# A change to a kernel

A Trainium2 kernel in raw Bass. Each change is traced through the code before it is run; then its result is given, and at the end why.

## The inputs

From the reference program:

~~~python
D_MODEL = 1024
BATCH = 1
SEQ = 256
DEPTH = 2
N_MIXERS = 2
N_POOL_LAYERS = (DEPTH + 1) // 2
N_MOBA_LAYERS = DEPTH // 2
POOL_WINDOWS = (2, 4, 8, 16)
N_POOL_GROUPS = len(POOL_WINDOWS)
POOL_GROUP_DIM = D_MODEL // N_POOL_GROUPS
N_HEADS = 16
HEAD_DIM = D_MODEL // N_HEADS
MOBA_BLOCK = 256
MOBA_TOPK = 3
Q_CHUNK = 32
N_EXPERT_GROUPS = 4
EXPERTS_PER_GROUP = 8
N_EXPERTS = N_EXPERT_GROUPS * EXPERTS_PER_GROUP
EXPERT_TOPK = 2
D_EXPERT = D_MODEL // 4
RMS_EPS = 1e-6
kernel_name = "hybrid_pool_moba_hmoe_adaln"
_drawn_inputs = setup_inputs
def setup_inputs(seed: int = 0) -> dict:
    key = jax.random.key(seed)
    ks = jax.random.split(key, 20)
    D, F, E, G = D_MODEL, D_EXPERT, N_EXPERTS, N_EXPERT_GROUPS
    nrm = lambda k, shape, s: jax.random.normal(k, shape, jnp.float32) * s
    return {
        "x": nrm(ks[0], (BATCH, SEQ, D), 1.0),
        "c": nrm(ks[1], (BATCH, D), 1.0),
        "ada_w": nrm(ks[2], (DEPTH, D, 6 * D), D ** -0.5),
        "ada_b": nrm(ks[3], (DEPTH, 6 * D), 0.02),
        "norm_mix_g": 1.0 + nrm(ks[4], (DEPTH, D), 0.05),
        "norm_ffn_g": 1.0 + nrm(ks[5], (DEPTH, D), 0.05),
        "pool_w": nrm(ks[6], (N_POOL_LAYERS, N_POOL_GROUPS, POOL_GROUP_DIM, POOL_GROUP_DIM), POOL_GROUP_DIM ** -0.5),
        "pool_scale": 1.0 + nrm(ks[7], (N_POOL_LAYERS, D), 0.1),
        "w_qkv": nrm(ks[8], (N_MOBA_LAYERS, D, 3 * D), D ** -0.5),
        "w_o": nrm(ks[9], (N_MOBA_LAYERS, D, D), D ** -0.5),
        "router_group_w": nrm(ks[10], (DEPTH, D, G), D ** -0.5),
        "router_expert_w": nrm(ks[11], (DEPTH, D, E), D ** -0.5),
        "exp_w_gate": nrm(ks[12], (DEPTH, E, D, F), D ** -0.5),
        "exp_w_up": nrm(ks[13], (DEPTH, E, D, F), D ** -0.5),
        "exp_w_down": nrm(ks[14], (DEPTH, E, F, D), F ** -0.5),
        "final_norm_g": 1.0 + nrm(ks[15], (D,), 0.05),
    }
def setup_inputs(seed=0):
    import zlib
    import numpy as np
    out = dict(_drawn_inputs(seed))
    spreads = {}
    factors = {}
    for name, (base, spread) in spreads.items():
        noise = np.random.default_rng([zlib.crc32(name.encode()), seed]).standard_normal(out[name].shape)
        drawn = base * np.exp(spread * noise) if base else spread * noise
        out[name] = __import__('jax').numpy.asarray(drawn.astype(out[name].dtype))
    for name, factor in factors.items():
        out[name] = (out[name] * factor).astype(out[name].dtype)
    return out
~~~

## The kernel

This version passes the check below. Parts that the changes do not touch are left out, as marked.

~~~python
from contextlib import ExitStack
import numpy as np
import concourse.bass as bass
from concourse import mybir
P = 128
SEQ, D, F, E = 256, 1024, 256, 32
NG, EPG, TOPK = 4, 8, 2
NH, DH = 16, 64
T = SEQ // P
KC = D // P
NSLOT = SEQ * TOPK
SB = NSLOT // P
CAP = 64
PAD = NSLOT + CAP
MAXOVF = NSLOT // CAP - 1
NL = NG + E
R = 4
STAGES = (20, 24, 28)
SLOT = 3 * D * F // P
# ... lines 20 to 29 left out
AX = mybir.AxisListType.X
ADA_AT = [(0, 0), (1, 0), (2, 0), (0, 1), (1, 1), (2, 1), (3, 1), (0, 2),
          (1, 10), (2, 10), (3, 10), (2, 11), (3, 11), (2, 12), (3, 12), (2, 13)]
POOL_AT = (3, 0)
QKV_AT = [(0, 11), (1, 11), (0, 12), (1, 12)]
WO_AT = [(3, 13), (2, 14)]
def exp_at(L, e):
    if L == 0:
        return (1 + e) % R, (9 + e) // R
    return (0, 1, 3, 2)[e % R], (13, 13, 14, 15)[e % R] + e // R
# ... lines 40 to 80 left out
def program(nc, x, c, ada_w, ada_b, norm_mix_g, norm_ffn_g, pool_w, pool_scale, w_qkv, w_o,
# ... lines 82 to 84 left out
    with ctx:
        def sb(name, shape, dt=F32):
            return ctx.enter_context(nc.sbuf_tensor(name, shape, dt))
        sems = {}
        def S(*name):
            key = "_".join(map(str, name))
            if key not in sems:
                sems[key] = ctx.enter_context(nc.semaphore(key))
            return sems[key]
# ... lines 94 to 116 left out
        ring = sb("ring", [P, R, SLOT])
# ... lines 118 to 124 left out
        reg_h = sb("reg_h", [P, T * D])
        reg_a = sb("reg_a", [P, KC * PAD])
        reg_b = sb("reg_b", [P, KC * PAD])
        reg_c = sb("reg_c", [P, 15 * P])
# ... lines 129 to 133 left out
        pickw = keep[:, T * NSLOT:2 * T * NSLOT].rearrange("p (t s) -> p t s", t=T)
# ... lines 135 to 139 left out
        hS = reg_a[:, :].rearrange("p (k s) -> p k s", k=KC)
        yS = [keep[:, 0:D], keep[:, D:2 * D], reg_h[:, 0:D], reg_h[:, D:2 * D]]
        yT = reg_b[:, :].rearrange("p (m s) -> p m s", m=KC)
        pwT = reg_c[:, 0:SB * SEQ].rearrange("p (s q) -> p s q", s=SB)
        Lsb = reg_c[:, 1536:1536 + SEQ]
# ... lines 145 to 149 left out
        sc = [[reg_c[:, 3 * P * (2 * b + a):3 * P * (2 * b + a + 1)] for a in range(2)] for b in range(2)]
        ss = sb("ss", [P, T])
        ssp = sb("ssp", [P, 2, T, 2])
        eps = sb("eps", [P, 1])
        spare = sb("spare", [P, 1])
        rt = sb("rt", [P, 5, T])
        rs = sb("rs", [P, 5, T])
        nmx = sb("nmx", [P, 2, 2, T])
        psm = sb("psm", [P, 2, 2, T])
        prc = sb("prc", [P, 2, 2, T])
        xe = sb("xe", [P, 2, KC, CAP])
        sil = reg_c[:, 1024:1280].rearrange("p (b f) -> p b f", b=2)
        he = reg_c[:, 1280:1536].rearrange("p (b f) -> p b f", b=2)
        heT = sb("heT", [P, 2, 2 * CAP])
        ye = sb("ye", [P, 2, D // 2])
# ... lines 165 to 167 left out
        def scratch(shape):
            n = int(np.prod(shape[1:]))
            ap = ye[0:shape[0], :, :].rearrange("p b d -> p (b d)")[:, taken[0]:taken[0] + n]
            taken[0] += n
            assert taken[0] <= 2 * (D // 2)
            if len(shape) == 3:
                return ap.rearrange("p (a b) -> p a b", a=shape[1])
            return ap.rearrange("p (a b c) -> p a b c", a=shape[1], b=shape[2]) if len(shape) == 4 else ap
        lg = scratch([P, T, NG + E])
        gm = scratch([P, T, 1])
        gd = scratch([P, T, NG])
        gsum = scratch([P, T, 1])
        geq = scratch([P, T, NG])
        goh = scratch([P, T, NG])
        prod = scratch([P, T, NG, EPG])
        se = [scratch([P, T, EPG]) for i in range(2)]
        emx = [scratch([P, T, 1]) for i in range(2)]
        eeq = scratch([P, T, EPG])
        ecm = scratch([P, T, 1])
        eoh = [scratch([P, T, EPG]) for i in range(2)]
        ed = scratch([P, T, 1])
        eden = scratch([P, T, 1])
# ... lines 190 to 211 stand in the diff
            return ring[:, s, 0:2048].rearrange("p (k f) -> p k f", k=KC)
        def up_w(s):
            return ring[:, s, 2048:4096].rearrange("p (k f) -> p k f", k=KC)
        def down_w(s):
            return ring[:, s, 4096:6144].rearrange("p (j d) -> p j d", j=2)
        def cols_w(s, n):
            return ring[:, s, 0:KC * n].rearrange("p (k n) -> p k n", k=KC)
        def qkv_w(s):
            return ring[:, s, :].rearrange("p (k g n) -> p k g n", k=KC, g=3)
# ... lines 221 to 229 left out
        def full_at(turn):
            return 16 * (turn + 1)
        def wait_item(eng, at):
            s, turn = at
            eng.wait_ge(S("ring_first", s), full_at(turn))
            eng.wait_ge(S("ring_mid", s), full_at(turn))
            eng.wait_ge(S("ring_last", s), full_at(turn))
        def acc_done(a, b):
            return (S("acc_act"), 2 * ADA_PE.index(a) + b + 1) if a in ADA_PE else (S("acc_dve"), ADA_DVE.index(a) + 1)
        def flag(eng, L, s):
            n = 2 * MAXOVF + 1 + s
            return eng.value_load(ov_i[0:1, L, n:n + 1], min_val=0, max_val=1)
# ... lines 242 to 258 left out
        def _(sp):
            def split3(at, dst, src, cuts):
                s, turn = at
                if turn:
                    sp.wait_ge(S("ring_free", s), turn)
                for (a, b), name in zip(cuts, ("ring_first", "ring_mid", "ring_last")):
# ... lines 265 to 269 left out
            def qkv(j):
                s, turn = QKV_AT[j]
                sp.wait_ge(S("ring_free", s), turn)
# ... lines 273 to 276 left out
            def expert(L, e, s, freed):
                sp.wait_ge(S("ring_free", s), freed)
                gsrc, usrc, dsrc = gate_d[L], up_d[L], down_d[L]
                sp.dma_start(ring[:, s, 0:2048], gsrc[bass.ds(e, 1), :, :].rearrange("a p n -> (a p) n"))\
                    .then_inc(S("ring_first", s), 16)
                sp.dma_start(ring[:, s, 2048:4096], usrc[bass.ds(e, 1), :, :].rearrange("a p n -> (a p) n"))\
                    .then_inc(S("ring_mid", s), 16)
                sp.dma_start(down_w(s), dsrc[bass.ds(e, 1), :, :, :].rearrange("a p j d -> (a p) j d"))\
                    .then_inc(S("ring_last", s), 16)
            def experts(L, e0, e1):
                with sp.Fori(0, (e1 - e0) // R) as i:
                    for u in range(R):
                        s, turn = exp_at(L, e0 + u)
                        expert(L, e0 + i * R + u, s, turn + i)
# ... lines 291 to 303 left out
            experts(0, 0, E)
# ... lines 305 to 320 left out
            experts(1, 0, E)
            for t in range(T):
                for b in range(2):
                    sp.wait_ge(S("result_ready"), 2 * t + b + 1)
                    cols = slice(b * 512, b * 512 + 512)
                    sp.dma_start(out_d[:, t, cols], result[:, t, cols]).then_inc(S("stored"), 16)
            sp.wait_ge(S("stored"), 16 * 2 * T)
        @block.gpsimd
        def _(pool):
# ... lines 330 to 348 stand in the diff
                with pool.If(n_ovf > 0):
                    with pool.Fori(0, n_ovf) as i:
                        off = pool.value_load(ov_i[0:1, L, bass.ds(i + MAXOVF, 1)], min_val=0, max_val=NSLOT)
                        pool.wait_ge(S("ovf_pe", L), i * 3 + 1)
                        nc.gpsimd.tensor_copy(xe[:, 0, :, :], hS[:, :, bass.ds(off, CAP)]).then_inc(S("ovf_xe", L), 1)
        @block.tensor
        def _(pe):
            def mm(o_, l_, r_, start, stop):
                return nc.tensor.matmul(o_, l_, r_, start=start, stop=stop)
            def part(a):
                s, turn = ADA_AT[a]
# ... lines 360 to 362 left out
                for kk in range(2):
                    if kk == 0:
                        pe.wait_ge(S("ring_first", s), full_at(turn))
                    else:
                        pe.wait_ge(S("ring_mid", s), full_at(turn))
                        pe.wait_ge(S("ring_last", s), full_at(turn))
                    for b, (lo, hi) in enumerate(((0, 512), (512, AC))):
                        for g in range(4):
                            k = 4 * kk + g
                            last = mm(bank[part_bank[a][b]][32 * g:32 * g + 32, 0:hi - lo],
# ... lines 373 to 375 left out
            def blocks(a, dst):
                one = quarter if a in ADA_PE else ones[:, 0:1]
                for j in range(NB):
                    if j in (0, 4):
                        pe.wait_ge(*acc_done(a, j // 4))
                    last = mm(dst[:, j:j + 1], acc[:, a % 2, j * P:(j + 1) * P], one, True, True)
                return last
            def cols(a):
                blocks(a, cols_at(a)).then_inc(S("cols_full"), 1)
            def strided(a, dst):
                one = quarter if a in ADA_PE else ones[:, 0:1]
                pe.wait_ge(*acc_done(a, 1))
                def turned(lo, hi, p0, which):
                    src = acc[:, a % 2, lo:hi].rearrange("p (q k) -> p k q", k=KC)
                    n = (hi - lo) // KC
                    for k in range(KC):
                        at = which * KC + k
                        last = mm(dst[p0:p0 + n, at:at + 1], src[:, k, :], one, True, True)
# ... lines 394 to 400 left out
            def squares(L, k):
                pe.wait_ge(S("sq_ready"), L * KC + k + 1)
                mm(bank[6][64 + 32 * (k % 2):96 + 32 * (k % 2), 0:SEQ], ones[:, 0:32], sqT[:, k, :], k < 2, k >= KC - 2)\
                    .then_inc(S("sums"), 1)
            def logits(L, k):
                return mm(bank[6][0:64, 0:SEQ], rwA[:, k, :], xT[:, k, :], k == 0, k == KC - 1)
            def route(L):
                pe.wait_ge(S("L_kept"), L + 1)
                for t in range(T):
                    last = mm(lg_at(t, NL + 1), Lsb[:, t * P:(t + 1) * P], pull, True, True)
# ... lines 411 to 417 left out
                if L == 0:
# ... lines 419 to 421 left out
                    part(7)
                pe.wait_ge(S("mask_ready"), L + 1)
                for t in range(T):
                    mm(bank[5][:, 0:E], ones[:, :], mask[:, t, :], t == 0, t == T - 1)
# ... lines 426 to 431 stand in the diff
                pe.wait_ge(S("pick_ready"), L * T + T)
                for k in range(KC):
                    if k >= 4:
                        pe.wait_ge(S("hS_ready"), L * KC + k - 3)
# ... lines 436 to 443 stand in the diff
                        for t in range(T):
                            last = nc.tensor.transpose(bank[6 + b][:, s * SEQ + t * P:s * SEQ + (t + 1) * P],
                                                       pickw[:, t, (2 * b + s) * P:(2 * b + s + 1) * P], ident)
                    last.then_inc(S("pwT_full"), 1)
            def hidden(dst, w, b):
                for k in range(KC):
                    for j in range(2):
                        last = mm(dst[j * CAP:(j + 1) * CAP, :], xe[:, b, k, :], w(k, j), k == 0, k == KC - 1)
# ... lines 452 to 454 left out
            def down(dst, wd, b):
                for j in range(2):
                    for half in range(2):
                        last = mm(dst[half * CAP:(half + 1) * CAP, :], heT[:, b, j * CAP:(j + 1) * CAP],
                                  wd[:, j, :].rearrange("p (c h q) -> p h c q", c=4, h=2)[:, half, :, :],
                                  j == 0, j == 1)
                return last
            def turn_ye(dst, b):
# ... lines 463 to 477 stand in the diff
                pe.wait_ge(S("dn_free", L), e + 1)
                pe.wait_ge(S("ring_last", s), fill)
                down(bank[2 + b], down_w(s), b).then_inc(S("dn_ready", L), 1)
            def turn_last(L, e, b):
                pe.wait_ge(S("ye_ready", L), e)
                turn_ye(bank[2 + b], b).then_inc(S("ye_turned", L), 1)
            def experts(L, e0, e1):
                with pe.Fori(0, (e1 - e0) // R) as i:
                    for u in range(R):
                        s, turn = exp_at(L, e0 + u)
# ... lines 488 to 494 stand in the diff
                pe.sem_inc(S("ovf_pe", L), 1)
                w = reg_h[:, :].rearrange("p (k j f) -> p k j f", k=KC, j=2)
                wd = reg_h[:, :].rearrange("p (j d) -> p j d", j=2)
                with pe.If(n_ovf > 0):
# ... lines 499 to 512 left out
            def combine(L, s):
                if s == 0:
                    for half, t in by_tile:
                        mm(bank[4 + half + 2 * t][:, :], ident, x_sb[:, t, half * 512:half * 512 + 512], True, False)
# ... lines 517 to 523 left out
                for half, t in by_tile:
                    last = mm(bank[4 + half + 2 * t][:, :], pwT[:, s, t * P:(t + 1) * P],
                              yS[s][:, half * 512:half * 512 + 512], False, s == SB - 1)
                    if s == SB - 1:
                        last.then_inc(S("moe_out", L), 1)
            def later_experts(L):
                experts(L, R, STAGES[0])
                pe.wait_ge(S("pwT_ready"), 2 * (L + 1))
                for s, e in enumerate(STAGES):
# ... lines 533 to 536 left out
                    for u in range(1, R):
                        expert_at(L, e + u)
                all_early = flag(pe, L, SB - 2)
                turn_last(L, E, 1)
                pe.wait_ge(S("dn_free", L), E + 2)
                with pe.If(all_early > 0):
                    combine(L, SB - 1)
                with pe.If(all_early < 1):
                    overflow(L)
                    for s in range(SB - 1):
                        with pe.If(flag(pe, L, s) < 1):
                            combine(L, s)
                    combine(L, SB - 1)
# ... lines 550 to 559 left out
            part(1)
            cols(1)
            pe.wait_ge(S("ones_ready"), 1)
            pe.wait_ge(S("band_loaded"), 16)
            for t in range(T):
                last = mm(bank[6][:, :], ones[:, :], band_sb[:, t, 0:2, :], t == 0, t == T - 1)
# ... lines 566 to 568 left out
            for k in range(KC):
                for t in range(T):
                    last = mm(two(0, k), h[:, t, k * P:(k + 1) * P], band_sb[:, t, k // 2, :], t == 0, t == T - 1)
# ... lines 572 to 574 left out
            for t in range(T):
                last = mm(bank[6][:, :], ones[:, :], band_sb[:, t, 2:4, :], t == 0, t == T - 1)
            last.then_inc(S("band_sums"), 1)
            part(2)
            pe.wait_ge(S("col_ready", 0), 1)
            cols(2)
            wait_item(pe, POOL_AT)
            pw = cols_w(POOL_AT[0], SEQ)
            for k in range(KC):
                pe.wait_ge(S("pT_ready"), 2 * (k // 2) + 2)
                for cc in range(2):
                    last = mm(mixed(0, k), pw[:, k // 2 * 2 + cc, k % 2 * P:(k % 2 + 1) * P], pT[:, k // 2 * 2 + cc, :],
# ... lines 587 to 589 left out
            part(3)
            pe.wait_ge(S("col_ready", 0), 2)
            cols(3)
            part(4)
            pe.wait_ge(S("col_ready", 0), 3)
            cols(4)
# ... lines 596 to 599 left out
            part(5)
            strided(5, strided_at)
            cols(5)
            pe.wait_ge(S("shw_ready"), 1)
            mm(bank[7][:, 128:128 + NL], ones[:, :], bsm[:, :], True, True).then_inc(S("bb_full"), 1)
            part(6)
            pe.wait_ge(S("col_ready", 0), 4)
            pe.wait_ge(S("bb_ready"), 1)
            cols(6)
            pe.wait_ge(S("rwA_ready"), 1)
            for k in range(KC):
# ... lines 611 to 618 stand in the diff
                for k in range(KC):
                    if k in (0, 4):
                        pe.wait_ge(S("xr_act" if k == 0 else "xr_dve"), t + 1)
                    last = nc.tensor.transpose(two(0, k)[:, t * P:(t + 1) * P], h[:, t, k * P:(k + 1) * P], ident)
                    if t and k % 2:
# ... lines 624 to 626 left out
            part(9)
            turn_rows(1)
            pe.wait_ge(S("x_rows"), 4)
            cols(8)
            cols(9)
            part(10)
            pe.wait_ge(S("col_ready", 1), 1)
            cols(10)
# ... lines 635 to 645 left out
            def bias_unit():
                pe.wait_ge(S("shw_ready"), 2)
                mm(place("bb")[:, 0:NL], ones[:, :], bsm[:, :], True, True).then_inc(S("unit_full"), 1)
# ... lines 649 to 655 left out
            def head_rows(name, m, which):
                dst = place(f"{name}{m}")
                w = qkv_w(QKV_AT[m // 2][0])
                for k in range(KC):
                    if name == "q" and m == 0:
                        pe.wait_ge(S("hT_dve" if k // 2 % 2 else "hT_act"), (2, 2, 1, 2, 3, 4, 3, 4)[k])
                    last = mm(dst[:, 0:SEQ], w[:, k, which, m % 2 * P:m % 2 * P + P], hT[:, k, :], k == 0, k == KC - 1)
                last.then_inc(S("unit_full"), 1)
            def values(j, t):
                dst = place(("va", "vb")[t] + str(j))
                w = qkv_w(QKV_AT[j][0])
                for k in range(KC):
                    last = mm(dst[:, 0:SEQ], hT[:, k, t * P:(t + 1) * P], w[:, k, 2, :], k == 0, k == KC - 1)
# ... lines 669 to 680 left out
            def turn(m):
# ... lines 682 to 708 left out
            def landed(j, which):
                pe.wait_ge(S(("ring_first", "ring_mid", "ring_last")[which], QKV_AT[j][0]), full_at(QKV_AT[j][1]))
# ... lines 711 to 745 left out
            turn(2)
# ... lines 747 to 751 left out
            turn(3)
# ... lines 753 to 762 left out
            turn(4)
# ... lines 764 to 768 left out
            turn(5)
# ... lines 770 to 779 left out
            turn(6)
            project(1, 0, 6)
            weigh(6)
            turn(7)
# ... lines 784 to 794 left out
                project(p, 6, 8)
                if p:
                    sums_and_logits(2 * p - 2)
                    sums_and_logits(2 * p - 1)
            sums_and_logits(6)
# ... lines 800 to 806 stand in the diff
        def _(act):
            def copy(o_, i_):
                return nc.scalar.activation(o_, i_, ACT.Identity)
            def root(i, t, src):
                nc.scalar.activation(rt[:, i, t], src, ACT.Sqrt, bias=eps[:, :], scale=1.0 / D).then_inc(S("rt_ready"), 1)
# ... lines 812 to 833 left out
            def route(L):
                act.wait_ge(S("gd_ready"), L + 1)
                nc.scalar.activation(gd[:, :, :], gd[:, :, :], ACT.Exp).then_inc(S("gexp"), 1)
                act.wait_ge(S("ed_ready"), L + 1)
                nc.scalar.activation(ed[:, :, :], ed[:, :, :], ACT.Exp).then_inc(S("gexp"), 1)
            def evac_gather(L):
                act.wait_ge(S("strided_ready"), L + 1)
                for k in range(KC):
                    act.wait_ge(S("gathered"), L * KC + k + 1)
                    nc.scalar.activation(hS[:, k, 0:NSLOT], bank[k % 4][:, :], ACT.Identity,
                                         scale=colq[:, L, 0, k:k + 1], bias=colq[:, L, 1, k:k + 1])\
                        .then_inc(S("hS_ready"), 1)
# ... lines 846 to 856 stand in the diff
            def load_table(func):
                nc.scalar.activation(spare[:, :], eps[:, :], func)
            def take_ye(L, e, b, s):
                act.wait_ge(S("dn_ready", L), e + 1)
                act.sem_inc(S("ring_free", s), 1)
                copy(ye[:, b, :], bank[2 + b][:, :]).then_inc(S("ye_ready", L), 1)
            def experts(L, e0, e1):
                with act.Fori(0, (e1 - e0) // R) as i:
                    for u in range(R):
                        silu(L, i * R + (e0 + u), u % 2)
# ... lines 867 to 872 stand in the diff
                n_ovf = act.value_load(ov_i[0:1, L, 2 * MAXOVF:2 * MAXOVF + 1], min_val=0, max_val=MAXOVF)
                with act.If(n_ovf > 0):
                    with act.Fori(0, n_ovf) as i:
                        e = act.value_load(ov_i[0:1, L, bass.ds(i, 1)], min_val=0, max_val=E - 1)
                        act.wait_ge(S("ovf_pe", L), i * 3 + 1)
                        act.dma_start(reg_h[:, :], gate_d[L][bass.ds(e, 1), :, :].rearrange("a p n -> (a p) n"))\
                            .then_inc(S("ovf_w", L), 16)
                        act.wait_ge(S("ovf_pe", L), i * 3 + 2)
                        act.dma_start(reg_h[:, :], up_d[L][bass.ds(e, 1), :, :].rearrange("a p n -> (a p) n"))\
                            .then_inc(S("ovf_w", L), 16)
                        act.wait_ge(S("ovf_pe", L), i * 3 + 3)
                        act.dma_start(reg_h[:, :].rearrange("p (j d) -> p j d", j=2),
                                      down_d[L][bass.ds(e, 1), :, :, :].rearrange("a p j d -> (a p) j d"))\
                            .then_inc(S("ovf_w", L), 16)
                        nc.scalar.activation(sil[:, 0, :], bank[0][:, 0:P], ACT.Silu).then_inc(S("ovf_sil", L), 1)
# ... lines 888 to 891 left out
            def later_experts(L):
                experts(L, R, STAGES[0])
                for s, e in enumerate(STAGES):
# ... lines 895 to 897 left out
                    for u in range(1, R):
                        expert_at(L, e + u)
                all_early = flag(act, L, SB - 2)
                with act.If(all_early > 0):
                    evac_yT(L, SB - 1)
                with act.If(all_early < 1):
                    overflow(L)
                    for s in range(SB - 1):
                        with act.If(flag(act, L, s) < 1):
                            evac_yT(L, s)
                    evac_yT(L, SB - 1)
# ... lines 909 to 918 left out
            nc.scalar.activation(cact[:, :], ccol[:, :], ACT.Silu).then_inc(S("cact_ready"), 1)
# ... lines 920 to 1006 left out
            def exps(m):
                for a in range(2):
                    p = sc[m % 2][a]
                    act.wait_ge(S("mx_ready"), 4 * m + 2 * a + 2)
                    for t in range(T):
                        cols = slice(t * P, t * P + (t + 1) * P)
# ... lines 1013 to 1091 left out
        def _(dve):
            steps = [0]
            def then(ins):
                steps[0] += 1
                ins.then_inc(S("dve_step"), 1)
                dve.wait_ge(S("dve_step"), steps[0])
            def tt(o_, a_, b_, op):
                return nc.vector.tensor_tensor(o_, a_, b_, op)
            def stt(o_, a_, s_, b_, op0, op1):
                return nc.vector.scalar_tensor_tensor(o_, a_, s_, b_, op0, op1)
            def ada_steps(a, k0, k1):
                d = ADA_DVE.index(a)
                s, turn = ADA_AT[a]
# ... lines 1105 to 1114 left out
                for k in range(k0, k1):
                    if k == 0:
                        ins = nc.vector.tensor_scalar(dst, w[:, k, :], cact[:, k:k + 1], None, ALU.mult)
                    else:
                        dve.wait_ge(S("acc_step"), (KC - 1) * d + k)
                        ins = stt(dst, w[:, k, :], cact[:, k:k + 1], dst, ALU.mult, ALU.add)
                    ins.then_inc(S("acc_step") if k < KC - 1 else S("acc_dve"), 1)
# ... lines 1122 to 1124 left out
            def reciprocal(i, t, n):
                dve.wait_ge(S("rt_ready"), ROOTS[i] + n)
                nc.vector.reciprocal(rs[:, i, t], rt[:, i, t]).then_inc(S("rs_ready"), 1)
            def column(L, v, src):
# ... lines 1129 to 1134 left out
                elif (L, v) == (0, G_M):
                    then(add_bias)
                    tt(dst, dst, pool_gain, ALU.mult).then_inc(S("col_ready", L), 1)
# ... lines 1138 to 1144 left out
            def router_shift(L):
                if L == 0:
                    dve.wait_ge(S("rw_loaded"), 16)
                then(tt(shw[:, :, :], rw[:, L, :, :], colp[:, L, SH_F, :].unsqueeze(2).broadcast_to([P, KC, NL]), ALU.mult))
                nc.vector.tensor_reduce(bsm[:, :], shw[:, :, :].rearrange("p k n -> p n k"), AX, ALU.add)\
                    .then_inc(S("shw_ready"), 1)
            def router_scale(L):
                if L == 0:
                    dve.wait_ge(S("rwA_clear"), 1)
                tt(rwA[:, :, 0:NL], rw[:, L, :, :], colp[:, L, SC_F, :].unsqueeze(2).broadcast_to([P, KC, NL]), ALU.mult)\
                    .then_inc(S("rwA_ready"), 1)
            def add_mixed(L, k, late=0):
# ... lines 1157 to 1161 left out
                stt(xT[:, k, :], mixed(L, k), colp[:, L, G_M, k:k + 1], xT[:, k, :], ALU.mult, ALU.add)\
# ... lines 1163 to 1165 left out
            def first_max(val, mx, n, oh, eq, cm):
                then(nc.vector.tensor_reduce(mx, val, AX, ALU.max))
                then(tt(eq, val, wide(mx, n), ALU.is_equal))
                then(tt(eq, eq, first8[:, EPG - n:EPG].unsqueeze(1).broadcast_to([P, T, n]), ALU.mult))
                then(nc.vector.tensor_reduce(cm, eq, AX, ALU.max))
                then(tt(oh, eq, wide(cm, n), ALU.is_equal))
            def route(L):
# ... lines 1173 to 1176 left out
                reciprocal(i, slice(0, T), 1)
# ... lines 1178 to 1180 left out
                for t in range(T):
                    last = stt(lg[:, t, :], lg_at(t, NL), rs[:, i, t:t + 1], bb[:, :], ALU.mult, ALU.add)
                then(last)
                first_max(lg[:, :, 0:NG], gm[:, :, :], NG, goh[:, :, :], geq[:, :, :], ecm[:, :, :])
                tt(gd[:, :, :], lg[:, :, 0:NG], wide(gm[:, :, :], NG), ALU.subtract).then_inc(S("gd_ready"), 1)
                el = lg[:, :, NG:NG + E].rearrange("p t (g j) -> p t g j", g=NG)
                for t in range(T):
                    last = tt(prod[:, t, :, :], el[:, t, :, :],
                              goh[:, t, :].unsqueeze(2).broadcast_to([P, NG, EPG]), ALU.mult)
                then(last)
                then(nc.vector.tensor_reduce(se[0][:, :, :], prod[:, :, :, :].rearrange("p t g j -> p t j g"), AX, ALU.add))
                first_max(se[0][:, :, :], emx[0][:, :, :], EPG, eoh[0][:, :, :], eeq[:, :, :], ecm[:, :, :])
                then(stt(se[1][:, :, :], eoh[0][:, :, :], -BIG, se[0][:, :, :], ALU.mult, ALU.add))
                first_max(se[1][:, :, :], emx[1][:, :, :], EPG, eoh[1][:, :, :], eeq[:, :, :], ecm[:, :, :])
                tt(ed[:, :, :], emx[1][:, :, :], emx[0][:, :, :], ALU.subtract).then_inc(S("ed_ready"), 1)
                for i in range(2):
                    for t in range(T):
                        last = tt(msk[i][:, t, :].rearrange("p (g j) -> p g j", g=NG),
                                  goh[:, t, :].unsqueeze(2).broadcast_to([P, NG, EPG]),
                                  eoh[i][:, t, :].unsqueeze(1).broadcast_to([P, NG, EPG]), ALU.mult)
                then(last)
                tt(mask[:, :, :], msk[0][:, :, :], msk[1][:, :, :], ALU.add).then_inc(S("mask_ready"), 1)
# ... lines 1203 to 1214 stand in the diff
                then(tt(offc[:, :], endc[:, :], cnt[:, :], ALU.subtract))
                nc.vector.tensor_copy(off_i[:, L, :], offc[0:1, :]).then_inc(S("off_ready"), 1)
                then(tt(posn[:, :, :], bank[5][:, E:3 * E].rearrange("p (t n) -> p t n", t=T),
                        offc[:, :].unsqueeze(1).broadcast_to([P, T, E]), ALU.add))
                for i in range(2):
                    then(tt(msk[i][:, :, :], msk[i][:, :, :], posn[:, :, :], ALU.mult))
                    then(nc.vector.tensor_reduce(slot_of[i][:, :, :], msk[i][:, :, :], AX, ALU.add))
                dve.wait_ge(S("x_back"), 4 * L + 4)
                for t in range(T):
# ... lines 1224 to 1229 stand in the diff
                                                 ALU.is_equal, ALU.mult))
                    then(nc.vector.tensor_scalar(tmp, iota, slot_of[1][:, t, :], wk[1][:, t, :],
                                                 ALU.is_equal, ALU.mult))
                    tt(pickw[:, t, :], pickw[:, t, :], tmp, ALU.add).then_inc(S("pickw_ready"), 1)
                    dve.wait_ge(S("pickw_ready"), L * T + t + 1)
                nc.vector.memset(hS[:, :, NSLOT:PAD], 0.0).then_inc(S("hS_pad"), 1)
                if L == 0:
                    dve.wait_ge(S("cols_full"), 8)
# ... lines 1238 to 1247 stand in the diff
                then(nc.vector.tensor_reduce(ov_n[:, :], ov_ind[:, :, :].rearrange("p q e -> p e q"), AX, ALU.add))
                then(nc.vector.tensor_tensor_scan(ov_end[:, :], ones[0:1, 0:E], ov_n[:, :], 0.0, ALU.mult, ALU.add))
                then(tt(ov_n[:, :], ov_end[:, :], ov_n[:, :], ALU.subtract))
                then(nc.vector.tensor_scalar(ov_last[:, :], end1, -float(CAP), None, ALU.add))
# ... lines 1252 to 1258 stand in the diff
                        1.0, 0.0, ALU.mult, ALU.add, ov_f[:, i:i + 1]))
# ... lines 1260 to 1265 stand in the diff
                for s, e in enumerate(STAGES):
                    n = 2 * MAXOVF + 1 + s
                    then(stt(ov_f[:, n:n + 1], offc[0:1, e:e + 1], float((s + 1) * P), ok, ALU.is_ge, ALU.mult))
                    ok = ov_f[:, n:n + 1]
            def yT_at(off):
                return yT[:, :, bass.ds(off, CAP)]
            def gated(L, off, b):
                return tt(yT_at(off), bank[2 + b][:, :].rearrange("p (m s) -> p m s", m=KC),
                          colp[:, L, G_F, :].unsqueeze(2).broadcast_to([P, KC, CAP]), ALU.mult)
            def put_y(L, e, b):
                off = dve.value_load(off_i[0:1, L, bass.ds(e, 1)], min_val=0, max_val=NSLOT)
                dve.wait_ge(S("ye_turned", L), e + 1)
                dve.wait_ge(S("dn_free", L), e + 2)
                gated(L, off, b).then_inc(S("dn_free", L), 1)
            def expert(L, e, b):
                dve.wait_ge(S("gu_ready", L), e + 1)
                dve.wait_ge(S("sil_ready", L), e + 1)
                tt(he[:, b, :], sil[:, b, :], bank[b][:, P:2 * P], ALU.mult).then_inc(S("he_ready", L), 1)
                dve.wait_ge(S("he_turned", L), e + 1)
                nc.vector.tensor_copy(heT[:, b, :], bank[b][:, 2 * P:3 * P]).then_inc(S("heT_ready", L), 1)
            def experts(L, e0, e1):
                with dve.Fori(0, (e1 - e0) // R) as i:
                    for u in range(R):
                        expert(L, i * R + (e0 + u), u % 2)
                        put_y(L, i * R + (e0 + u - 1), 1 - u % 2)
            def expert_at(L, e):
                expert(L, e, e % 2)
                if e:
                    put_y(L, e - 1, 1 - e % 2)
            def overflow(L):
                n_ovf = dve.value_load(ov_i[0:1, L, 2 * MAXOVF:2 * MAXOVF + 1], min_val=0, max_val=MAXOVF)
                with dve.If(n_ovf > 0):
                    with dve.Fori(0, n_ovf) as i:
                        off = dve.value_load(ov_i[0:1, L, bass.ds(i + MAXOVF, 1)], min_val=0, max_val=NSLOT)
                        dve.wait_ge(S("ovf_sil", L), i + 1)
                        tt(he[:, 0, :], sil[:, 0, :], bank[0][:, P:2 * P], ALU.mult).then_inc(S("ovf_he", L), 1)
# ... lines 1302 to 1306 left out
                        gated(L, off, 0).then_inc(S("ovf_y", L), 1)
# ... lines 1308 to 1311 left out
            def later_experts(L):
                experts(L, R, STAGES[0])
                for s, e in enumerate(STAGES):
# ... lines 1315 to 1317 left out
                    for u in range(1, R):
# ... lines 1319 to 1321 left out
                all_early = flag(dve, L, SB - 2)
                put_y(L, E - 1, 1)
                with dve.If(all_early > 0):
                    evac_yT(L, SB - 1)
                with dve.If(all_early < 1):
                    overflow(L)
                    for s in range(SB - 1):
                        with dve.If(flag(dve, L, s) < 1):
                            evac_yT(L, s)
                    evac_yT(L, SB - 1)
                if L == 0:
                    ada_steps(8, 2, 6)
            def tile_sum(L, t):
                dve.wait_ge(S("ssp_ready", L), 2 * t + 2)
                tt(ss[:, t:t + 1], ssp[:, L, t, 0:1], ssp[:, L, t, 1:2], ALU.add).then_inc(S("ss_ready", L), 1)
                reciprocal(2 + 2 * L, slice(t, t + 1), t + 1)
# ... lines 1338 to 1342 left out
            for t in range(T):
                reciprocal(0, slice(t, t + 1), t + 1)
# ... lines 1345 to 1353 left out
            for k in range(KC):
                dve.wait_ge(S("pT_full"), k // 2 + 1)
                dve.wait_ge(S("shb_ready"), k + 1)
                stt(pT[:, k, :], two(0, k), colp[:, 0, SC_M, k:k + 1], shb[:, k, :], ALU.mult, ALU.add)\
# ... lines 1358 to 1366 left out
            router_shift(0)
            dve.wait_ge(S("cols_full"), 7)
            column(0, SC_F, raw_columns(SC_F))
            router_scale(0)
            nc.vector.tensor_copy(craw[:, G_F, 0:2], raw_columns(G_F)[:, 0:2]).then_inc(S("g_kept"), 1)
# ... lines 1372 to 1377 stand in the diff
                nc.vector.tensor_copy(x_sb[:, t, half * 512:half * 512 + 512], bank[4 + half + 2 * t][:, :])\
                    .then_inc(S("x_rows"), 1)
            def scaled_half(t):
                nc.vector.tensor_scalar(h[:, t, 512:D], bank[5 + 2 * t][:, :], rs[:, 2, t:t + 1], None, ALU.mult)\
# ... lines 1382 to 1395 left out
            for k in (2, 3, 6, 7):
                dve.wait_ge(S("hT_full"), k // 2 + 1)
                nc.vector.tensor_scalar(hT[:, k, :], two(0, k), colp[:, 1, SC_M, k:k + 1], colp[:, 1, SH_M, k:k + 1],
                                        ALU.mult, ALU.add).then_inc(S("hT_dve"), 1)
# ... lines 1400 to 1404 left out
            def front(m):
                if m >= 2:
                    dve.wait_ge(S("pT_turned"), 2 * m - 2)
                for a in range(2):
                    hd = 2 * m + a
                    dve.wait_ge(S("s_full"), hd + 1)
                    stt(sc[m % 2][a], alibi, slopes[:, hd:hd + 1], bank[1 + 2 * (m % 2) + a][:, 0:3 * P],
                        ALU.mult, ALU.add).then_inc(S("s_read"), 1)
                    dve.wait_ge(S("s_read"), hd + 1)
                    for t in range(T):
                        nc.vector.tensor_reduce(nmx[:, m % 2, a, t:t + 1], sc[m % 2][a][:, t * P:t * P + (t + 1) * P],
                                                AX, ALU.max, negate=True).then_inc(S("mx_ready"), 1)
            def back(m):
                for a in range(2):
                    dve.wait_ge(S("exp_done"), 4 * m + 2 * a + 2)
                    then(nc.vector.reciprocal(prc[:, m % 2, a, :], psm[:, m % 2, a, :]))
                    for t in range(T):
                        p = sc[m % 2][a][:, t * P:t * P + (t + 1) * P]
                        nc.vector.tensor_scalar(p, p, prc[:, m % 2, a, t:t + 1], None, ALU.mult)\
# ... lines 1424 to 1471 left out
            for k in range(2, KC):
                add_mixed(1, k)
            for k in range(KC):
                add_mixed(1, k, late=1)
# ... lines 1476 to 1481 stand in the diff
                tile_sum(1, t)
                for half in range(2):
                    cols = slice(half * 512, half * 512 + 512)
                    stt(result[:, t, cols], bank[4 + half + 2 * t][:, :], rs[:, 4, t:t + 1], gfin[:, cols],
                        ALU.mult, ALU.mult).then_inc(S("result_ready"), 1)
# ... lines 1487 to 1505 left out
~~~

## The check

Each version is built for the chip and then run in the instruction-level simulator with its race detector on. The run must end, and the outputs must be finite and agree with the reference within bounds. A version can fail by a data race, a semaphore race, a deadlock, NaN or inf, wrong values, a read of memory that it has not written, or a refusal by the build. The simulator fills memory that was never written with NaN and refuses most reads of bytes that still belong to an earlier tile.

## Change 1, to the kernel above

~~~diff
--- before.py
+++ after.py
@@ -190,22 +190,16 @@
         wk = [scratch([P, T, 1]) for i in range(2)]
         msk = [scratch([P, T, E]) for i in range(2)]
         mask = scratch([P, T, E])
-        cnt = scratch([P, E])
-        endc = scratch([P, E])
-        offc = scratch([P, E])
+        counted = sb("counted", [P, 3, E])
+        cnt, endc, offc = (counted[:, i, :] for i in range(3))
         posn = scratch([P, T, E])
         slot_of = [scratch([P, T, 1]) for i in range(2)]
         off_i = sb("off_i", [1, 2, E], I32)
         NC_ = SEQ // CAP - 1
-        ov_ind = scratch([1, NC_, E])
-        ov_n = scratch([1, E])
-        ov_end = scratch([1, E])
-        ov_rank = scratch([1, NC_, E])
-        ov_start = scratch([1, NC_, E])
-        ov_tmp = reg_c[0:1, 1536:1536 + NC_ * E].rearrange("p (q e) -> p q e", q=NC_)
-        ov_last = scratch([1, E])
-        ov_dump = reg_c[0:1, 1632:1632 + NC_ * E].rearrange("p (q e) -> p q e", q=NC_)
-        ov_f = scratch([1, 2 * MAXOVF + SB])
+        ov_ind, ov_rank, ov_start, ov_tmp, ov_dump = (
+            reg_h[0:1, i * NC_ * E:(i + 1) * NC_ * E].rearrange("p (q e) -> p q e", q=NC_) for i in range(5))
+        ov_n, ov_end, ov_last = (reg_h[0:1, (5 * NC_ + i) * E:(5 * NC_ + i + 1) * E] for i in range(3))
+        ov_f = reg_h[0:1, (5 * NC_ + 3) * E:(5 * NC_ + 3) * E + 2 * MAXOVF + SB]
         ov_i = sb("ov_i", [1, 2, 2 * MAXOVF + SB], I32)
         bank = [ctx.enter_context(nc.psum_tensor(f"bank{i}", [P, 512], F32)) for i in range(8)]
         def gate_w(s):
@@ -330,19 +324,21 @@
             nc.gpsimd.memset(ones[:, :], 1.0).then_inc(S("ones_ready"), 1)
             nc.gpsimd.memset(eps[:, :], EPS).then_inc(S("eps_ready"), 1)
             nc.gpsimd.memset(rwA[:, :, :], 0.0).then_inc(S("rwA_clear"), 1)
-            def pick_tokens(L, e, b):
-                off = pool.value_load(off_i[0:1, L, bass.ds(e, 1)], min_val=0, max_val=NSLOT)
+            def offset(L, e):
+                return pool.value_load(off_i[0:1, L, bass.ds(e, 1)], min_val=0, max_val=NSLOT)
+            def pick_tokens(L, off, b):
                 nc.gpsimd.tensor_copy(xe[:, b, :, :], hS[:, :, bass.ds(off, CAP)]).then_inc(S("xe_ready", L), 1)
             for L in range(2):
                 pool.wait_ge(S("off_ready"), L + 1)
+                off = offset(L, 1)
+                pool.wait_ge(S("hS_pad"), L + 1)
                 pool.wait_ge(S("hS_ready"), L * KC + KC)
-                pool.wait_ge(S("hS_pad"), L + 1)
-                pick_tokens(L, 0, 0)
-                pick_tokens(L, 1, 1)
+                pick_tokens(L, off, 1)
                 with pool.Fori(1, E // 2) as i:
                     for b in range(2):
+                        off = offset(L, i * 2 + b)
                         pool.wait_ge(S("gu_ready", L), i * 2 + (b - 1))
-                        pick_tokens(L, i * 2 + b, b)
+                        pick_tokens(L, off, b)
                 pool.wait_ge(S("ovf_ready"), L + 1)
                 pool.wait_ge(S("gu_ready", L), E)
                 n_ovf = pool.value_load(ov_i[0:1, L, 2 * MAXOVF:2 * MAXOVF + 1], min_val=0, max_val=MAXOVF)
@@ -426,6 +422,8 @@
                 mm(bank[5][:, E:2 * E], tri, mask[:, 0, :], True, True)
                 mm(bank[5][:, 2 * E:3 * E], ones[:, :], mask[:, 0, :], True, False)
                 mm(bank[5][:, 2 * E:3 * E], tri, mask[:, 1, :], False, True).then_inc(S("counts"), 1)
+                if L == 0:
+                    cols(7)
             def gather(L):
                 pe.wait_ge(S("xr_ready", L), 4)
                 pe.wait_ge(S("x_kept"), 4 * L + 4)
@@ -436,8 +434,7 @@
                     for t in range(T):
                         last = mm(bank[k % 4][:, :], h_str[:, t, k, :], pick[:, t, :], t == 0, t == T - 1)
                     last.then_inc(S("gathered"), 1)
-                if L == 0:
-                    cols(7)
+            def turn_weights(L):
                 pe.wait_ge(S("pickw_ready"), L * T + T)
                 for b in range(2):
                     for s in range(2):
@@ -463,15 +460,30 @@
                 for cq in range(4):
                     last = nc.tensor.transpose(dst[:, cq * P:(cq + 1) * P], ye[:, b, cq * P:(cq + 1) * P], ident)
                 return last
-            def expert(L, e, s, fill, b, first=False):
+            def first_expert(L):
+                s, turn = exp_at(L, 0)
+                fill = full_at(turn)
                 gu = ring[:, s, 0:4096].rearrange("p (g k j f) -> p k j g f", g=2, k=KC, j=2)
-                pe.wait_ge(S("xe_ready", L), e + 1)
+                pe.wait_ge(S("ring_first", s), fill)
+                pe.wait_ge(S("ring_mid", s), fill)
+                for k in range(KC):
+                    pe.wait_ge(S("hS_ready"), L * KC + max(k, 4) + 1)
+                    for j in range(2):
+                        last = mm(bank[0][j * CAP:(j + 1) * CAP, 0:F], hS[:, k, 0:CAP], gu[:, k, j, :, :],
+                                  k == 0, k == KC - 1)
+                last.then_inc(S("gu_ready", L), 1)
+                turn_weights(L)
+                expert_end(L, 0, s, fill, 0)
+            def expert(L, e, s, fill, b):
+                gu = ring[:, s, 0:4096].rearrange("p (g k j f) -> p k j g f", g=2, k=KC, j=2)
+                pe.wait_ge(S("xe_ready", L), e)
                 pe.wait_ge(S("ring_first", s), fill)
                 pe.wait_ge(S("ring_mid", s), fill)
                 pe.wait_ge(S("heT_ready", L), e + 1)
                 hidden(bank[b][:, 0:F], lambda k, j: gu[:, k, j, :, :], b).then_inc(S("gu_ready", L), 1)
-                if not first:
-                    turn_last(L, e, 1 - b)
+                turn_last(L, e, 1 - b)
+                expert_end(L, e, s, fill, b)
+            def expert_end(L, e, s, fill, b):
                 pe.wait_ge(S("he_ready", L), e + 1)
                 turn_he(bank[b], b).then_inc(S("he_turned", L), 1)
                 pe.wait_ge(S("heT_ready", L), e + 3)
@@ -488,7 +500,7 @@
                         expert(L, i * R + (e0 + u), s, i * 16 + full_at(turn), u % 2)
             def expert_at(L, e):
                 s, turn = exp_at(L, e)
-                expert(L, e, s, full_at(turn), e % 2, first=e == 0)
+                expert(L, e, s, full_at(turn), e % 2)
             def overflow(L):
                 pe.wait_ge(S("ovf_ready"), L + 1)
                 n_ovf = pe.value_load(ov_i[0:1, L, 2 * MAXOVF:2 * MAXOVF + 1], min_val=0, max_val=MAXOVF)
@@ -611,8 +623,8 @@
                 logits(0, k).then_inc(S("logits"), 1)
             route(0)
             gather(0)
-            pe.wait_ge(S("pwT_ready"), 2)
-            for e in range(R):
+            first_expert(0)
+            for e in range(1, R):
                 expert_at(0, e)
             later_experts(0)
             def turn_rows(t):
@@ -800,7 +812,8 @@
             sums_and_logits(7)
             route(1)
             gather(1)
-            for e in range(R):
+            first_expert(1)
+            for e in range(1, R):
                 expert_at(1, e)
             later_experts(1)
         @block.scalar
@@ -846,11 +859,12 @@
                 act.wait_ge(S("hS_ready"), L * KC + KC)
                 act.sem_inc(S("heT_ready", L), 2)
                 act.sem_inc(S("dn_free", L), 2)
+                load_table(ACT.Silu)
+            def evac_weights(L):
                 for b in range(2):
                     act.wait_ge(S("pwT_full"), L * 2 + b + 1)
                     copy(pwT[:, 2 * b:2 * b + 2, :], bank[6 + b][:, :].rearrange("p (s q) -> p s q", s=2))\
                         .then_inc(S("pwT_ready"), 1)
-                load_table(ACT.Silu)
             def silu(L, e, b):
                 act.wait_ge(S("gu_ready", L), e + 1)
                 nc.scalar.activation(sil[:, b, :], bank[b][:, 0:P], ACT.Silu).then_inc(S("sil_ready", L), 1)
@@ -867,6 +881,8 @@
                         take_ye(L, i * R + (e0 + u), u % 2, exp_at(L, e0 + u)[0])
             def expert_at(L, e):
                 silu(L, e, e % 2)
+                if e == 0:
+                    evac_weights(L)
                 take_ye(L, e, e % 2, exp_at(L, e)[0])
             def overflow(L):
                 act.wait_ge(S("dn_free", L), E + 2)
@@ -1203,12 +1219,6 @@
                 if L == 0:
                     dve.wait_ge(S("strided_full"), 1)
                     strided_columns(0, strided_at.rearrange("p (w k) -> p w k", w=2))
-                dve.wait_ge(S("gexp"), L * 2 + 2)
-                then(nc.vector.tensor_reduce(gsum[:, :, :], gd[:, :, :], AX, ALU.add))
-                then(nc.vector.tensor_scalar(eden[:, :, :], ed[:, :, :], 1.0, None, ALU.add))
-                then(tt(eden[:, :, :], eden[:, :, :], gsum[:, :, :], ALU.mult))
-                then(nc.vector.reciprocal(wk[0][:, :, :], eden[:, :, :]))
-                then(tt(wk[1][:, :, :], wk[0][:, :, :], ed[:, :, :], ALU.mult))
                 dve.wait_ge(S("counts"), L + 1)
                 then(nc.vector.tensor_copy(cnt[:, :], bank[5][:, 0:E]))
                 then(nc.vector.tensor_tensor_scan(endc[:, :], ones[:, 0:E], cnt[:, :], 0.0, ALU.mult, ALU.add))
@@ -1224,6 +1234,12 @@
                     then(nc.vector.tensor_scalar(pick[:, t, :], iota, slot_of[0][:, t, :], None, ALU.is_equal))
                     stt(pick[:, t, :], iota, slot_of[1][:, t, :], pick[:, t, :], ALU.is_equal, ALU.add)\
                         .then_inc(S("pick_ready"), 1)
+                dve.wait_ge(S("gexp"), L * 2 + 2)
+                then(nc.vector.tensor_reduce(gsum[:, :, :], gd[:, :, :], AX, ALU.add))
+                then(nc.vector.tensor_scalar(eden[:, :, :], ed[:, :, :], 1.0, None, ALU.add))
+                then(tt(eden[:, :, :], eden[:, :, :], gsum[:, :, :], ALU.mult))
+                then(nc.vector.reciprocal(wk[0][:, :, :], eden[:, :, :]))
+                then(tt(wk[1][:, :, :], wk[0][:, :, :], ed[:, :, :], ALU.mult))
                 for t in range(T):
                     tmp = reg_c[:, 1024:1024 + NSLOT]
                     then(nc.vector.tensor_scalar(pickw[:, t, :], iota, slot_of[0][:, t, :], wk[0][:, t, :],
@@ -1238,10 +1254,18 @@
                     then(nc.vector.tensor_copy(craw[:, G_F, 2:KC], cols_at(7)))
                     dve.wait_ge(S("g_kept"), 1)
                     column(0, G_F, craw[:, G_F, :])
-                overflow_list()
-                ins = nc.vector.tensor_copy(ov_i[:, L, :], ov_f[:, :])
-                ins.then_inc(S("ovf_ready"), 1)
-            def overflow_list():
+            def overflow_list(L, part):
+                if part == 0:
+                    list_starts()
+                    list_items(0, 1)
+                elif part == 1:
+                    list_items(1, 4)
+                elif part == 2:
+                    list_items(4, MAXOVF)
+                else:
+                    list_flags()
+                    nc.vector.tensor_copy(ov_i[:, L, :], ov_f[:, :]).then_inc(S("ovf_ready"), 1)
+            def list_starts():
                 n1, end1, off1 = cnt[0:1, :], endc[0:1, :], offc[0:1, :]
                 for q in range(NC_):
                     then(nc.vector.tensor_scalar(ov_ind[:, q, :], n1, float(CAP * (q + 1)), None, ALU.is_gt))
@@ -1252,7 +1276,8 @@
                 for q in range(NC_):
                     then(nc.vector.tensor_scalar(ov_rank[:, q, :], ov_n[:, :], float(q), None, ALU.add))
                     then(stt(ov_start[:, q, :], off1, float(CAP * (q + 1)), ov_last[:, :], ALU.add, ALU.min))
-                for i in range(MAXOVF):
+            def list_items(i0, i1):
+                for i in range(i0, i1):
                     then(stt(ov_tmp[:, :, :], ov_rank[:, :, :], float(i), ov_ind[:, :, :], ALU.is_equal, ALU.mult))
                     then(nc.vector.tensor_tensor_reduce(
                         ov_dump[:, :, :], ov_tmp[:, :, :], iota[0:1, 0:E].unsqueeze(1).broadcast_to([1, NC_, E]),
@@ -1260,6 +1285,7 @@
                     then(nc.vector.tensor_tensor_reduce(
                         ov_dump[:, :, :], ov_tmp[:, :, :], ov_start[:, :, :],
                         1.0, 0.0, ALU.mult, ALU.add, ov_f[:, MAXOVF + i:MAXOVF + i + 1]))
+            def list_flags():
                 then(nc.vector.tensor_copy(ov_f[:, 2 * MAXOVF:2 * MAXOVF + 1], ov_end[:, E - 1:E]))
                 ok = ov_n[:, 0:1]
                 then(nc.vector.tensor_scalar(ok, ov_end[:, E - 1:E], 0.5, None, ALU.is_lt))
@@ -1372,6 +1398,7 @@
             route(0)
             for e in range(R):
                 expert_at(0, e)
+                overflow_list(0, e)
             later_experts(0)
             def keep_row(t, half):
                 dve.wait_ge(S("ssp_ready", 0), 2 * t + half + 1)
@@ -1476,6 +1503,7 @@
             route(1)
             for e in range(R):
                 expert_at(1, e)
+                overflow_list(1, e)
             later_experts(1)
             dve.wait_ge(S("gfin_loaded"), 16)
             for t in range(T):
~~~

### Trace

1. The hunks in order.
 - Allocation: `cnt`, `endc`, `offc` leave `scratch` (in `ye`) for a new `counted` [P,3,32]. All `ov_*` floats go to `reg_h[0:1, ...]`.
 - Pool: token 0 is no longer picked. The `hS_pad` wait now stands before expert 1's pick, and `xe_ready` counts start at expert 1.
 - PE `route`: `cols(7)` now follows the counts. `gather` is split, with the `pickw_ready` wait and the transposes in `turn_weights`.
 - PE `first_expert`: reads `hS[:, k, 0:CAP]`, writes `bank[0]`, increments `gu_ready`, then calls `turn_weights`. `expert` waits for `xe_ready >= e`.
 - PE calls: `first_expert(L)`, then experts 1 to 3. The `pwT_ready` wait before layer 0's experts goes.
 - ACT: the pwT evacuation moves into `evac_weights`, after `silu(L, 0)`.
 - DVE: the `gexp` block moves after `pick`. `overflow_list` is cut into four parts, one after each of experts 0 to 3.

2. Extent of the new overflow list. `NC_` = 256/64 - 1 = 3, `MAXOVF` = 7, `SB` = 4. Five blocks of 96 floats give 480, three of 32 give 576, and `ov_f` takes 2*7+4 = 18, ending at 594. That lies inside `reg_h[0, 0:1024]`, the row of `yS[2]`. `counted` adds 384 bytes per partition.

3. Does the list overwrite `h` while the gather reads it? Part 0 runs after DVE's `expert(L, 0, 0)`, which waits for `gu_ready >= 1`. That increment is on the last `first_expert` matmul, issued after all gather matmuls. The Trainium skill's TensorE page says matmuls complete in program order, so `gu_ready` covers the gather's reads. As for the other end, the last part finishes after expert 3, whereas `yS[2]` belongs to the third stage, e = 28. No clash in the printed lines.

4. Are the list's inputs still alive? `ye` is overwritten by ACT's `take_ye` for expert 0, and part 0 reads `n1, end1, off1` after that. Those are now in `counted`, so they survive. `ov_n`, `ov_end`, `ov_ind` are all in `reg_h`, each written in `list_starts` before use. `ov_f` positions 0 to 6 and 7 to 13 are written over i = 0, 1..3, 4..6; 14 to 17 by `list_flags`. The home of `iota` is in left-out lines.

5. Pool counts. Expert 1's pick is the first increment of `xe_ready`. The loop for i = 1 gives e = 2, waiting for `gu_ready >= 1`, and e = 3, waiting for 2; at i = 15, e = 31 waits for 30. PE's `expert` e waits for `xe_ready >= e`: 1, 2, ..., 31. The buffer `xe[:, 0]` first used by e = 2 is not read by expert 0 at all. Counts agree.

6. PSUM in `first_expert`. The gather uses `bank[k % 4]`, so k = 4 is the last user of bank 0. The wait `hS_ready >= L*KC + max(k, 4) + 1` is 5 for k = 0..4 in layer 0, which means ACT has evacuated k = 4, then 6, 7, 8. Bank 0 is free before the first matmul writes it. Columns 0:64 of `hS` do not meet the padding at 512:576, so the missing `hS_pad` wait does no harm to the operand itself.

7. What else did the removed order protect? Formerly expert 0's path was: DVE finishes both `pickw` tiles, then `memset(...)` increments `hS_pad`; Pool waits for it, picks, increments `xe_ready`; PE waits for that, increments `gu_ready`; ACT's `silu(L, 0)` starts. Silu of expert 0 thus followed all of DVE's weight work.

8. Which bytes does that order guard? DVE uses `tmp = reg_c[:, 1024:1024 + NSLOT]`, columns 1024 to 1535. The silu output is `sil = reg_c[:, 1024:1280]`, so `sil[:, 0, :]` is columns 1024 to 1151. These are the same bytes on all 128 partitions.

9. Is there a new edge from DVE's last `tmp` read to `silu(L, 0)`? DVE after the change: `pick` for t = 0, 1 with `pick_ready`; the `gexp` wait and five chained small operations; then for each t it writes `pickw`, writes `tmp`, and reads `tmp` in the add that increments `pickw_ready`.
 - PE's gather waits for `pick_ready >= L*T + T`, before the five operations.
 - `first_expert` waits for `ring_first`, `ring_mid` and `hS_ready`; `hS_ready` comes from ACT's `evac_gather`, which needs `gathered` and `strided_ready`. In layer 0 the strided columns are made before the counts in DVE's order.
 - The `gu_ready` increment is on the matmul before `turn_weights`; `pickw_ready` is waited for only inside `turn_weights`.
 - ACT: after `evac_gather` its printed waits are `hS_ready >= L*KC + KC`, then `gu_ready >= 1` in `silu`. The pwT wait, which does imply `pickw_ready`, is in `evac_weights`, called after `silu(L, e, e % 2)`.
 So no printed edge leads from either `tmp` access to the silu write. Engines run independently, as the Trainium skill's architecture page states; sixteen gather matmuls and eight evacuations only make the collision less likely in time.

10. Could the wait in ACT's call sequence be hidden? The calling lines 920 to 1006 are left out, but nothing printed suggests a `pickw_ready` or `hS_pad` wait there; formerly none was needed on ACT. The same gap exists in layer 1, where the same functions are called.

11. `cols(7)`: it now follows the increment of `counts` directly, while DVE reads `bank[5][:, 0:E]` and `bank[5][:, E:3 * E]`. Before, `pick_ready` stood between. The bank of `cols_at(7)` is in left-out lines, so a bank conflict or its absence cannot be shown.

12. `evac_weights` and the pwT banks: PE fills banks 6 and 7 after `pickw_ready`, ACT copies after `pwT_full`, and `later_experts` waits for `pwT_ready >= 2 * (L + 1)` before using pwT. That covers the removed early wait.

13. Weighing. The counts, extents and PSUM reuse of the new first expert close. The overlay of `sil` on `tmp` lost the edge that ran through `hS_pad` and `xe_ready`, and nothing printed replaces it. The race detector is expected to report ACT's silu write against DVE's `tmp` accesses in layer 0, even if the timing would leave values right. The forecast is a data race.

Verdict before the run: it fails with a data race (chance of passing: 12 in 100).

### Result

The version failed with a data race.

~~~text
RaceCondition: Single-core race (core 0)
WRITE(reg_c) without proper synchronization with prior op READ(reg_c) which is DVE instruction #90, but this WRITE is only synchronized with DVE instructions through #79.
Prior Instruction I-4904 : DVE TensorTensor wait:S[dve_step]>=44 out=[dt.float32@keep_set+1536:[[2048, 128], [1, 512]]] in=[dt.float32@keep_set+1536:[[2048, 128], [1, 512]], dt.float32@reg_c_set+1024:[[1920, 128], [1, 512]]] op=AluOpType.add  update:S[pickw_ready]++1
Current Instruction I-3856 : ACT Activation wait:S[gu_ready_0]>=1 out=[dt.float32@reg_c_set+1024:[[1920, 128], [1, 128]]] in=[dt.float32@bank0_set:[[512, 128], [1, 128]], 0, 1, 0] func=ActivationFunctionType.Silu  update:S[sil_ready_0]++1
~~~

## Trying a fix

Steps 7 to 9 already found it: ACT's I-3856 writes `sil` at `reg_c` 1024, knowing DVE only through #79, while I-4904, DVE #90, reads `tmp` there and increments `pickw_ready`. ACT must wait for both tiles before `silu(L, 0)`; this leaves expert 0's early matmuls alone.

~~~diff
--- before.py
+++ after.py
@@ -881,4 +881,6 @@
                         take_ye(L, i * R + (e0 + u), u % 2, exp_at(L, e0 + u)[0])
             def expert_at(L, e):
+                if e == 0:
+                    act.wait_ge(S("pickw_ready"), L * T + T)
                 silu(L, e, e % 2)
                 if e == 0:
~~~

`pickw_ready` reaches `L * T + T` only after both `tmp` reads, so every later ACT write of `sil` follows them, in both layers. DVE reaches those increments without any result of `silu(L, 0)`, so no cycle of waits appears. The remaining risk is a fault that the first stop hid: the moved `cols(7)`, the home of `iota` in left-out lines, or the new list in `reg_h`. The printed counts close, which outweighs this. Chance of passing: 84 in 100.

The patched version passed the check.

The check confirms that the wait closes the race and that nothing behind it shows; the patched version was not run on a chip. It cures the fault in both layers, giving up only the overlap of expert 0's Silu with DVE's weight work. "ACT must wait" is too strong: bytes of its own for `tmp` would also do. That both layers reach this branch at expert 0 rests on left-out calling lines.

## Why change 1 failed

An overlay needs an edge from the last reader of the old contents to the first writer of the new. In the passing kernel PE waited for `pickw_ready` in `gather`, ACT's `evac_gather` waited for `pwT_full`, and Pool's first pick for `hS_pad`. The rule comes from code and message; the architecture page calls unsynchronised access by independent engines a real hazard. A chip could therefore build wrong pick weights; not run there.

The trace in hindsight. Step 9 decided it, with step 8's overlap; the cause and the layer 0 location agree with the message.

A false phrase, step 9: "`pickw_ready` is waited for only inside `turn_weights`". DVE also has `dve.wait_ge(S("pickw_ready"), L * T + t + 1)`; on PE the phrase holds, so the finding stands. Steps 7 and 13 give just the `hS_pad` route; the `gather` wait and the `pwT_full` wait gave the same order. Step 12 calls layer 0's removed `pwT_ready` wait covered; that holds for the use of `pwT` only, since the wait had also held back expert 0's Silu. Step 1's "token 0" should read expert 0. Step 4's "after that" is not an order in the code: ACT's `take_ye` for expert 0 and DVE's part 0 both follow expert 0's `heT` copy, with no printed edge between them; the move to `counted` is needed all the same.

Step 10 rested on left-out lines 920 to 1006; the message confirms for layer 0 that no such ACT wait was there. Step 11's doubt about `cols(7)` was left open: the patched version keeps that placement and the simulator accepts it. No second fault was claimed, and none showed. Counted back from #90 over the printed DVE instructions, with each wait taken as part of the instruction after it, #79 is the t = 1 `pick` operation that increments `pick_ready`, the semaphore that `gather` waits for.

To carry over. When a change removes a wait, or moves a wait or an evacuation later, list the overlaid scratch which that wait also ordered, and look for another edge from its last reader to the new first writer.
